# A change to a kernel

A Trainium2 kernel in raw Bass. Each change is traced through the code before it is run; then its result is given, and at the end why.

## The inputs

From the reference program:

~~~python
D_MODEL = 1024
BATCH = 1
SEQ = 1024
DEPTH = 1
PLE_DIM = 256
GRID_W = 64
H_DIFF = 4
DH_DIFF = 64
DV_DIFF = 2 * DH_DIFF
H_NA = 8
DH_NA = 64
WIN_R = 8
WIN_C = 16
N_BUCKETS = 32
MAX_DIST = 128
Q_BLOCK = 128
W_A = H_DIFF * DV_DIFF
W_B = H_NA * DH_NA
D_MIX = W_A + W_B
SPLITS = (
    2 * H_DIFF * DH_DIFF,
    2 * H_DIFF * DH_DIFF,
    W_A,
    W_A,
    W_B,
    W_B,
    W_B,
    W_B,
)
D_IN = sum(SPLITS)
EPS = 1e-6
NEG = -1e30
_first_inputs = first_inputs
_narrow_inputs = first_inputs
DEPTH_2 = 2
SSM_GROUP = 16
N_GROUPS = D_MODEL // SSM_GROUP
SSM_STATE = 64
DT_MIN = 1e-3
DT_MAX = 1e-1
N_HEADS = 8
QK_NOPE = 128
QK_ROPE = 64
V_HEAD = 128
Q_LORA = 384
KV_LORA = 256
ROPE_THETA = 10000.0
SM_SCALE = (QK_NOPE + QK_ROPE) ** -0.5
NEG_INF = -1e30
D_FF = 4 * D_MODEL
N_A_LAYERS = DEPTH_2 // 2
N_B_LAYERS = DEPTH_2 - N_A_LAYERS
DN_ALPHA = (2 * DEPTH_2) ** 0.25
DN_BETA = (8 * DEPTH_2) ** -0.25
LN_EPS = 1e-5
RMS_EPS = 1e-6
_drawn_inputs = setup_inputs
def setup_inputs(seed=0):
    out = dict(first_inputs(seed))
    for name, value in second_inputs(seed + 1).items():
        if name != "x":
            out[name + "_2"] = value
    return out
def setup_inputs(seed=0):
    import zlib
    import numpy as np
    out = dict(_drawn_inputs(seed))
    spreads = {}
    factors = {'ssm_lam_re_2': 8.0,
     'ssm_lam_im_2': 2.829,
     'ssm_log_dt_2': 2.872,
     'ssm_b_re_2': 3.937,
     'ssm_b_im_2': 3.941,
     'ssm_c_re_2': 4.003,
     'ssm_c_im_2': 3.935,
     'kv_norm_g_2': 8.0,
     'q_norm_g_2': 8.0}
    for name, (base, spread) in spreads.items():
        noise = np.random.default_rng([zlib.crc32(name.encode()), seed]).standard_normal(out[name].shape)
        drawn = base * np.exp(spread * noise) if base else spread * noise
        out[name] = __import__('jax').numpy.asarray(drawn.astype(out[name].dtype))
    for name, factor in factors.items():
        out[name] = (out[name] * factor).astype(out[name].dtype)
    return out
~~~

## The kernel

This version passes the check below. Parts that the changes do not touch are left out, as marked.

~~~python
from contextlib import ExitStack
import numpy as np
import concourse.bass as bass
from concourse import mybir
F32 = mybir.dt.float32
F32R = mybir.dt.float32r
I32 = mybir.dt.int32
ALU = mybir.AluOpType
ACT = mybir.ActivationFunctionType
AX_X = mybir.AxisListType.X
P = 128
SEQ = 1024
D = 1024
NT = SEQ // P
KT = D // P
HALF = 512
CH = 256
# ... lines 18 to 25 left out
PLE = 256
N_GROUPS, GCH, NST = 64, 16, 64
PAIRS = N_GROUPS // 2
CL = 8
NCHK = SEQ // CL
N_HEADS, NOPE, ROPE, VH = 8, 128, 64, 128
Q_LORA, KV_LORA = 384, 256
# ... lines 33 to 48 left out
    def at(self, *idx):
        return Pair(self.hi[idx], self.lo[idx])
# ... lines 51 to 56 left out
def stay_awake(nc, chip, bank, count, col=0):
# ... lines 58 to 61 left out
        self.nc, self.ctx, self.count = nc, ctx, 0
        self.ps = ctx.enter_context(nc.psum_tensor("banks", [P, 8, HALF], F32))
        self.held = nc.alloc_semaphore(name="held")
        self.ident = self.at("ident", 206, [P, P])
# ... lines 66 to 68 left out
    def at(self, name, kb, shape, dt=F32):
        self.count += 1
        return self.nc.alloc_sbuf_tensor_at(f"{name}_{self.count}", shape, dt, offset=int(BASE + kb * KB))
# ... lines 72 to 75 left out
def sems(nc, ctx, prefix, names):
    made = [nc.alloc_semaphore(name=f"{prefix}_{n}") for n in names.split()]
    USED.extend(made)
    return made
def recycle(nc, keep=()):
# ... lines 81 to 86 left out
class RowNorm:
    def __init__(self, nc, chip, tag, gain, shift, x, dst=None, banks=(4, 5, 6, 7)):
        self.nc, self.chip, self.x, self.dst, self.banks = nc, chip, x, dst, banks
# ... lines 90 to 95 left out
        self.landed, self.stat, self.var, self.cen, self.root, self.scaled, self.done = sems(
            nc, None, tag, "landed stat var cen root scaled done")
# ... lines 98 to 102 left out
        for dst, src in zip((self.gtile, self.btile), self.params):
            sp.dma_start(dst[:, :], row_bcast(src)).then_inc(self.landed, 16)
    def centre(self, dve, j, src=None):
        v, x = self.nc.vector, self.x
        src = x[:, j, :] if src is None else src
# ... lines 108 to 167 left out
class Stream:
    def __init__(self, nc, chip, ctx, tag, kb, kt, cols, sources, per=1):
        self.nc, self.kt, self.cols, self.sources, self.per = nc, kt, cols, sources, per
# ... lines 171 to 177 left out
        self.landed, self.hi, self.split = sems(nc, ctx, tag, "landed hi split")
        self.begun = False
    def load(self, eng, n, first=False):
        if not first:
            eng.wait_ge(self.split, n)
        for dst, src in self.sources(self.raw, n):
# ... lines 184 to 196 left out
    def do_split(self, pool, n, b, done=None):
        nc, buf = self.nc, self.bufs[b]
        pool.wait_ge(self.landed, (n + 1) * (16 * self.per))
        if done:
            pool.wait_ge(done[0], done[1])
            pool.sem_inc(self.held, 1)
        nc.gpsimd.tensor_copy(buf.hi[:, :, :], self.raw[:, :, :]).then_inc(self.hi, 1)
        pool.wait_ge(self.hi, n + 1)
        per = max(1, self.kt // 4)
        for k in range(0, self.kt, per):
            hi, lo, raw = (t[:, k:k + per, :] for t in (buf.hi, buf.lo, self.raw))
            ins = nc.gpsimd.tensor_tensor(lo, raw, f32(hi), ALU.subtract)
        ins.then_inc(self.split, 1)
# ... lines 210 to 215 left out
class InPlaceStream:
# ... lines 217 to 221 left out
        self.landed, self.hi, self.split = sems(nc, None, tag, "landed hi split")
        self.begun = False
    def load(self, eng, n, first=False):
        if not first:
            eng.wait_ge(self.landed, 16 * self.per * n)
        for dst, src in self.sources(self.raws[n % 2], n):
# ... lines 228 to 235 left out
    def do_split(self, pool, n):
        nc, buf, raw = self.nc, self.bufs[n % 2], self.raws[n % 2]
        pool.wait_ge(self.landed, (n + 1) * (16 * self.per))
        nc.gpsimd.tensor_copy(buf.hi[:, :, :], raw[:, :, :]).then_inc(self.hi, 1)
        pool.wait_ge(self.hi, n + 1)
        nc.gpsimd.tensor_tensor(buf.lo[:, :, :], raw[:, :, :], f32(buf.hi[:, :, :]), ALU.subtract).then_inc(self.split, 1)
class Mixers:
    def __init__(self, nc, chip, io):
        self.nc, self.chip, self.io = nc, chip, io
        at = chip.at
# ... lines 246 to 250 left out
        self.at = at("probsT", 120, [P, 2, SEQ])
# ... lines 252 to 265 left out
        def take(shape):
            n = int(np.prod(shape))
            first = [next(cols) for _ in range(n)][0]
# ... lines 269 to 288 left out
UNITS = [(kind, n) for n in range(4) for kind in "DN"]
# ... lines 290 to 292 left out
def column_block(u):
    kind, n = UNITS[u]
    return n if kind == "D" else H_DIFF + n
def stage_mixers(nc, chip, io, ws, x1, x_rows):
# ... lines 297 to 311 left out
        rows = chip.ps[:, 4, :] if UNITS[u][0] == "D" else m.yu[:, 4 * q:4 * q + 4, :].rearrange("p n i -> p (n i)")
# ... lines 313 to 315 left out
    with ExitStack() as ctx:
# ... lines 317 to 322 left out
        (s_whi, s_split, s_p, s_pe, s_sq, s_red, s_rp, s_qn, s_qt, s_qh, s_ql) = sems(
            nc, ctx, "mxp", "whi split p pe sq red rp qn qt qh ql")
# ... lines 325 to 339 left out
        def columns(c):
            kind, n = UNITS[c // 2]
            first = (0 if kind == "D" else 4 * HALF) + (2 * HALF if c % 2 else 0) + n * P
# ... lines 343 to 422 left out
        def _(pool):
            def split(piece):
                c, k = piece // 4, 2 * (piece % 4)
                w, src = m.w[c % 2], m.raw[:, k:k + 2, :]
# ... lines 427 to 531 left out
        def _(pe):
# ... lines 533 to 564 left out
            def scores(g):
# ... lines 566 to 569 left out
                if kind_of(g) == "D":
                    parts = [(h * HALF, HALF, h) for h in range(2)]
                    first = 0
                else:
                    first, n, _ = grid_keys(t)
# ... lines 575 to 613 left out
            def values(g):
# ... lines 615 to 624 left out
                else:
                    first, n, _ = grid_keys(t)
# ... lines 627 to 632 left out
            def out_transposes(u, q):
# ... lines 634 to 641 left out
                for n in range(4):
                    src = m.yu[:, 4 * q + n, :] if UNITS[u][0] == "D" else m.vz[:, u % 2, 4 * q + n, P:2 * P]
# ... lines 644 to 719 left out
        def _(act):
# ... lines 721 to 732 left out
            def taken(n):
                u, b, j = n // (2 * NT), (n // NT) % 2, n % NT
                act.wait_ge(s_p, n + 1)
                src = chip.ps[:, 6, 0:CH]
# ... lines 737 to 783 left out
            def out_hi(u, q):
# ... lines 785 to 788 left out
                if u < NU - 1:
                    if q == 0 and u:
                        act.wait_ge(s_yd, 32 * u)
                    dst = m.yst.hi[:, :]
                else:
                    dst = m.yt.hi[:, column_block(u), :]
# ... lines 795 to 871 left out
        def _(dve):
# ... lines 873 to 901 left out
            def biased(g):
                u, t = g // NT, g % NT
                dense, n = kind_of(g) == "D", UNITS[u][1]
                first, blocks, row = grid_keys(t)
# ... lines 906 to 948 left out
            def evacuate(g):
                dve.wait_ge(s_t, 2 * g + 2)
                dst = m.at[:, g % 2, HALF:SEQ] if kind_of(g) == "D" else m.at[:, 1, 0:HALF]
# ... lines 952 to 1080 left out
    ws = Stream(nc, chip, None, tag + "w", (raw, first, second, third), KT, CH,
                lambda raw, n: [(raw[:, :, :], w_v[:, :, order[n] * CH:(order[n] + 1) * CH])])
# ... lines 1083 to 1085 left out
        low, last = min(a, c), abs(a - c) // size
# ... lines 1087 to 1089 left out
    ws.bufs[0], ws.bufs[2] = (Pair(bufs[0][n], bufs[1][n]) for n in range(2))
    ws.both = Pair(*both)
# ... lines 1092 to 1102 left out
        self.nc, self.chip, self.ws, self.rows, self.x, self.x_scale, self.norm = nc, chip, ws, rows, x, x_scale, norm
# ... lines 1104 to 1188 left out
S5_PB = 4
class S5:
    def __init__(self, chip):
        self.chip = chip
        at = chip.at
        self.rot = [at(f"rot{c}", 160 + 16 * c, [P, PAIRS, NCHK]) for c in range(2)]
        self.ap = [at(f"a_powers{c}", 192 + 1.125 * c, [P, PAIRS, CL + 1]) for c in range(2)]
        self.apr = [at(f"a_powers_back{c}", 194.25 + c, [P, PAIRS, CL]) for c in range(2)]
        self.bb = [at(f"b_bar{c}", 196.25 + 2 * c, [P, PAIRS, GCH]) for c in range(2)]
        self.c = [at(f"c{c}", 200.25 + 2 * c, [P, PAIRS, GCH]) for c in range(2)]
        self.d = at("d", 204.25, [GCH, N_GROUPS])
        kept = [at(f"small{n}", 204.5 + 0.125 * n, [P, PAIRS]) for n in range(8)]
        self.mag8, self.co, self.s1, self.t0, self.t1, self.t2, self.ur, self.ui = kept
        self.braw = [at(f"b_raw{c}", 120 + 2 * c, [P, PAIRS, GCH]) for c in range(2)]
        self.cdup = [at(f"c_nat{c}", 124 + 4 * c, [P, 8, P]) for c in range(2)]
        self.bt = [at(f"b_tmp{n}", 132 + 2 * n, [P, PAIRS, GCH]) for n in range(2)]
# ... lines 1205 to 1233 stand in the diff
        sp.dma_start(self.ldt[:, :], row_bcast(io["ssm_log_dt_2"])).then_inc(self.landed, 16)
        for c, name in enumerate(("ssm_b_re_2", "ssm_b_im_2")):
            sp.dma_start(self.braw[c][:, :, :], io[name].rearrange("(a q) s c -> (q s) a c", q=2)).then_inc(self.landed, 16)
        for c, name in enumerate(("ssm_c_re_2", "ssm_c_im_2")):
            for h in range(2):
# ... lines 1239 to 1242 left out
def stage_mixer_product(nc, chip, io, ws, yt, x, xt, pt, t, then):
    chunks = D // CH
# ... lines 1245 to 1247 left out
    with ExitStack() as ctx:
        s_mm, s_ev, s_tr, s_v, s_e, s_ap, s_bb, s_cc, s_p, s_pn, s_ph, s_pl, s_t, s_hi, s_lo = sems(
# ... lines 1250 to 1264 left out
        def _(sp):
            ws.load(sp, 1)
            t.load(sp, io)
            sp.dma_start(pn[:, :, :], p_rows[:, 0:NT // 2, :]).then_inc(s_p, 16)
            ws.load(sp, 2)
            sp.wait_ge(s_pn, 2)
            sp.dma_start(pn[:, :, :], p_rows[:, NT // 2:NT, :]).then_inc(s_p, 16)
            ws.load(sp, 3)
# ... lines 1273 to 1278 stand in the diff
            ws.do_split(pool, 2, 2)
            ws.do_split(pool, 3, 0, (s_mm, NT))
# ... lines 1281 to 1288 stand in the diff
                for b in range(4):
                    last = nc.tensor.transpose(chip.ps[:, bank, b * P:(b + 1) * P], t.cdup[c][:, 4 * n + b, :],
                                               chip.ident[:, :])
                last.then_inc(s_tr, 1)
            def embeddings(i):
# ... lines 1294 to 1312 left out
            for u in range(narrow):
# ... lines 1314 to 1318 left out
                tile(chip.ps[:, u % 4, 0:CH], n, n, j).then_inc(s_mm, 1)
                if u == 5:
                    pe.wait_ge(t.landed, 160)
                    for c in range(2):
                        nc.tensor.transpose(chip.ps[:, 4, c * PAIRS:(c + 1) * PAIRS], t.lam_n[c][:, :],
                                            chip.ident[0:PAIRS, 0:PAIRS]).then_inc(s_tr, 1)
# ... lines 1325 to 1328 left out
                if u == 9:
                    pe.wait_ge(s_p, 16)
# ... lines 1331 to 1336 left out
                if u == 13:
                    pe.wait_ge(s_p, 32)
# ... lines 1339 to 1342 left out
            pe.wait_ge(ws.split, chunks)
            for j in range(NT):
# ... lines 1345 to 1349 left out
                last.then_inc(s_mm, 1)
# ... lines 1351 to 1357 left out
        def _(act):
            def output_rows(c, n):
                act.wait_ge(s_tr, 3 + 2 * c + n)
                src = chip.ps[:, (5, 6, 7, 4)[2 * c + n], :].rearrange("p (a q c) -> p a q c", q=2, c=GCH)
                for h in range(2):
                    rows = slice(NST * h, NST * h + NST)
                    nc.scalar.activation(t.c[c][rows, n * 16:(n + 1) * 16, :], src[rows, :, h, :], ACT.Copy).then_inc(s_cc, 1)
# ... lines 1365 to 1389 left out
        def _(dve):
# ... lines 1391 to 1426 left out
            def tt(out, a, b, op):
                link(nc.vector.tensor_tensor(out, a, b, op))
# ... lines 1429 to 1482 left out
            dve.sem_inc(s_bb, 1)
            while lows[0] < NT:
                turn()
def rotations(nc, dve, t, tmp, s_rot, between):
# ... lines 1487 to 1492 left out
    def tt(out, a, b, op):
        link(nc.vector.tensor_tensor(out, a, b, op))
# ... lines 1495 to 1506 left out
    for k in range(7):
        n = 1 << k
        pairs = min(PAIRS, 512 // n)
# ... lines 1510 to 1522 left out
def stage_gated_embedding(nc, chip, io, ws, xt, pt, x, t):
    KP = PLE // P
    chunks = D // CH
    with ExitStack() as ctx:
        s_mm, s_sig, s_pr, s_ev, s_rot = sems(nc, ctx, "ge", "mm sig pr ev rot")
        sig = chip.at("gate", 96, [P, 2, CH])
        tmp = [chip.at(f"rot_tmp{n}", 98 + 2 * n, [P, 512]) for n in range(2)]
        block = ctx.enter_context(nc.Block())
# ... lines 1531 to 1544 stand in the diff
                pe.wait_ge(ws.split, n + 1)
                for j in range(NT):
                    u = n * NT + j
                    if u >= 4:
                        pe.wait_ge(s_ev, u - 3)
                    for src, k0, kn, bank in ((xt, 0, KT, 2 * (u % 4)), (pt, KT, KP, 2 * (u % 4) + 1)):
# ... lines 1551 to 1553 left out
                    last.then_inc(s_mm, 1)
            pe.wait_ge(s_ev, chunks * NT - 3)
            stay_awake(nc, chip, 0, 9)
        @block.scalar
        def _(act):
            for u in range(chunks * NT):
                act.wait_ge(s_mm, u + 1)
# ... lines 1561 to 1564 left out
        def _(dve):
# ... lines 1566 to 1575 left out
            def between():
                calls[0] += 1
                if calls[0] % 4 == 0 and tiles[0] < chunks * NT:
                    gated()
            rotations(nc, dve, t, tmp, s_rot, between)
            while tiles[0] < chunks * NT:
                gated()
def stage_s5(nc, chip, io, t, x, y, then):
# ... lines 1584 to 1602 stand in the diff
        hs = [chip.at(f"hs{n}", 146.5 + 2 * n, [P, PB, NCHK]) for n in range(4)]
        diag = chip.at("diag", 154.5, [GCH, N_GROUPS, GCH])
        bbs = [[chip.at(f"bbs{e}{c}", 158.5 + e / 2 + c / 4, [P, PB, GCH]) for c in range(2)] for e in range(2)]
        block = ctx.enter_context(nc.Block())
        def pairs(z, b):
# ... lines 1608 to 1613 stand in the diff
                if b >= 2:
                    sp.wait_ge(s_y, b - 1)
# ... lines 1616 to 1655 stand in the diff
            def tokens(b):
                pe.wait_ge(s_xb, b + 1)
                if b:
                    pe.wait_ge(s_ptc, 2 * b)
                for gg in range(GB):
                    last = nc.tensor.transpose(chip.ps[:, 4 + gg // 4, (gg % 4) * P:(gg % 4 + 1) * P],
                                               xb[:, gg, :, :].rearrange("p j c -> p (j c)"), chip.ident[:, :])
# ... lines 1663 to 1678 stand in the diff
                pe.wait_ge(s_uc, 2 * b + 2)
                if b:
                    pe.wait_ge(s_sr, 6 * b - 1)
                for c in range(2):
                    for gg in range(GB):
# ... lines 1684 to 1687 left out
                last.then_inc(s_s, 1)
            def kernels(b):
                pe.wait_ge(s_q, 2 * b + 2)
                pe.wait_ge(s_bb, 2 * b + 2)
                if b:
                    pe.wait_ge(s_ke, b)
# ... lines 1694 to 1700 left out
                if b == 0:
                    pe.wait_ge(s_z, 3)
# ... lines 1703 to 1707 left out
                last.then_inc(s_kt, 1)
            def outputs(b):
                pe.wait_ge(s_tm, 128 * (b + 1))
                pe.wait_ge(s_h, 4 * b + 4)
                if b:
                    pe.wait_ge(s_g, 2 * b)
                else:
                    pe.wait_ge(s_hw, 4)
# ... lines 1716 to 1726 left out
                last.then_inc(s_y, 1)
# ... lines 1728 to 1750 left out
        def _(act):
            def by_chunk(b):
                if b:
                    act.wait_ge(s_ut, b)
                nc.scalar.activation(xb[:, :, :, :].rearrange("p g j c -> p j g c"),
                                     x[:, :, b * P:(b + 1) * P].rearrange("p j (g c) -> p j g c", c=GCH),
                                     ACT.Copy).then_inc(s_xb, 1)
            def tokens_out(b):
                act.wait_ge(s_ut, b + 1)
                if b >= 3:
                    act.wait_ge(s_y, b - 2)
                for n in range(2):
                    nc.scalar.activation(u[b % 3][:, 4 * n:4 * n + 4, :].rearrange("p g n -> p (g n)"),
                                         chip.ps[:, 4 + n, :], ACT.Copy).then_inc(s_uc, 1)
            def in_matrix_out(b):
                act.wait_ge(s_pt, b + 1)
                if b:
                    act.wait_ge(s_s, b)
                for c in range(2):
                    nc.scalar.activation(pt[c][:, :, :].rearrange("p a n -> p (a n)"), chip.ps[:, (4 if b else 0) + c, :],
                                         ACT.Copy).then_inc(s_ptc, 1)
            def in_columns(b):
                if b >= 2:
                    act.wait_ge(s_kt, b - 1)
# ... lines 1775 to 1785 stand in the diff
                    act.wait_ge(s_tm, 128 * b)
                nc.scalar.activation(kt[:, :, :].rearrange("p (a h) n -> p h a n", h=2),
                                     chip.ps[0:GCH, 2:4, :].rearrange("p h (a n) -> p h a n", n=P),
                                     ACT.Copy).then_inc(s_ke, 1)
            def gelu(b):
                act.wait_ge(s_y, b + 1)
                for n in range(2):
                    dst = y[:, :, b * P:(b + 1) * P].rearrange("p j (a h c) -> p h a j c", h=2, c=GCH)[:, n]
                    nc.scalar.activation(dst, chip.ps[:, n, :].rearrange("p (a j c) -> p a j c", a=PB, c=GCH),
                                         ACT.Gelu_apprx_tanh).then_inc(s_g, 1)
            by_chunk(0)
            in_matrix_out(0)
# ... lines 1798 to 1809 stand in the diff
                    gelu(b - 1)
                if b + 2 < NB:
                    tokens_out(b + 2)
                if b + 3 < NB:
                    by_chunk(b + 3)
# ... lines 1815 to 1821 stand in the diff
        def _(dve):
            def turned(b):
                dve.wait_ge(s_s, b + 1)
                r0, r1 = (pairs(z, b) for z in t.rot)
                S = [chip.ps[:, 6 + c, :].rearrange("p (a n) -> p a n", a=PB) for c in range(2)]
                w = [z[:, :, :] for z in tmp]
                nc.vector.tensor_tensor(w[0], S[0], r0, ALU.mult).then_inc(s_sr, 1)
                nc.vector.tensor_tensor(w[1], S[1], r1, ALU.mult).then_inc(s_sr, 1)
                dve.wait_ge(s_sr, 6 * b + 2)
                nc.vector.tensor_tensor(g[0][:, :, :], w[0], w[1], ALU.subtract).then_inc(s_sr, 1)
                dve.wait_ge(s_sr, 6 * b + 3)
                nc.vector.tensor_tensor(w[0], S[1], r0, ALU.mult).then_inc(s_sr, 1)
                nc.vector.tensor_tensor(w[1], S[0], r1, ALU.mult).then_inc(s_sr, 1)
# ... lines 1835 to 1847 stand in the diff
                if b:
                    dve.wait_ge(s_y, b)
                r0, r1 = (pairs(z, b)[:, :, 0:m] for z in t.rot)
                h0, h1 = (z[:, :, 0:m] for z in ht)
                out = [z[:, :, 1:NCHK] for z in hs]
                nc.vector.tensor_tensor(out[0], h0, r0, ALU.mult).then_inc(s_h, 1)
                nc.vector.tensor_tensor(out[1], h1, r1, ALU.mult).then_inc(s_h, 1)
# ... lines 1855 to 1872 stand in the diff
                turned_back(b)
class GatedStream(Stream):
    def __init__(self, nc, chip, io):
        w = io["ssm_w_glu_2"].rearrange("(k p) n -> p k n", p=P)
# ... lines 1877 to 1880 left out
    def load_ahead(self, sp):
        for dst, src in self.sources(self.ahead, 0):
            sp.dma_start(dst, src).then_inc(self.landed, 16)
# ... lines 1884 to 1891 left out
def stage_glu(nc, block, chip, ws, y, yt, gt, then):
    with ExitStack() as ctx:
        s_mm, s_sig, s_pr, s_hi, s_lo, s_t, s_thi, s_tlo = sems(nc, ctx, "glu", "mm sig pr hi lo t thi tlo")
# ... lines 1895 to 1915 left out
        def _(pe):
# ... lines 1917 to 1927 left out
            def unit(b, u, h):
# ... lines 1929 to 1931 left out
                last.then_inc(s_mm, 1)
# ... lines 1933 to 1936 left out
            for h in range(2):
# ... lines 1938 to 1943 left out
                last.then_inc(s_mm, 1)
# ... lines 1945 to 2011 left out
class HiddenWeights:
# ... lines 2013 to 2017 left out
        self.landed, self.hi, self.split = sems(nc, None, tag, "landed hi split")
    def load(self, sp, n, b, first=False):
# ... lines 2020 to 2022 left out
    def do_split(self, pool, n, b):
        buf, raw = self.bufs[b], self.raws[b]
        pool.wait_ge(self.landed, (n + 1) * 16)
        pool.sem_inc(self.held, 1)
        self.nc.gpsimd.tensor_copy(buf.hi[:, :, :], raw[:, :, :]).then_inc(self.hi, 1)
        pool.wait_ge(self.hi, n + 1)
        for k in range(0, KT, 2):
            ins = self.nc.gpsimd.tensor_tensor(buf.lo[:, k:k + 2, :], raw[:, k:k + 2, :], f32(buf.hi[:, k:k + 2, :]),
                                               ALU.subtract)
        ins.then_inc(self.split, 1)
class TermWeights:
# ... lines 2034 to 2037 left out
        self.nc, self.held, self.chunks = nc, chip.held, D_FF // FB - 2
# ... lines 2039 to 2043 left out
        self.landed, self.hi, self.split = sems(nc, None, tag, "landed hi split")
# ... lines 2045 to 2076 left out
    def do_split(self, pool, n, b):
        buf = self.bufs[b]
        pool.wait_ge(self.landed, (n + 1) * 16)
        self.nc.gpsimd.tensor_copy(buf.hi[:, :, :], self.raw[:, :, :]).then_inc(self.hi, 1)
        pool.wait_ge(self.hi, self.TERMS * self.chunks + b + 1)
        for c in range(4):
            cols = slice(c * CH, (c + 1) * CH)
            ins = self.nc.gpsimd.tensor_tensor(buf.lo[:, :, cols], self.raw[:, :, cols], f32(buf.hi[:, :, cols]), ALU.subtract)
        ins.then_inc(self.split, 1)
def stage_mlp(nc, block, chip, tag, product, w1, w2, xt, x, at1, at2, norm, store=None, latent=None, heads=None):
    first = product.norm
    NB = D_FF // FB
# ... lines 2089 to 2091 left out
    with ExitStack() as ctx:
# ... lines 2093 to 2412 left out
        def _(dve):
# ... lines 2414 to 2513 left out
            def summed(j):
# ... lines 2515 to 2546 left out
class Latents:
# ... lines 2548 to 2550 left out
        at = chip.at
        self.nc, self.chip, self.io, self.rows = nc, chip, io, rows
# ... lines 2553 to 2571 left out
        self.landed = sems(nc, None, "latld", "kv q small")
# ... lines 2573 to 2575 left out
        self.made, self.squared, self.even, self.rooted, self.scaled = (
            sems(nc, None, f"lat{name}", "kv q") for name in ("made", "squared", "even", "rooted", "scaled"))
# ... lines 2578 to 2581 left out
        io = self.io
# ... lines 2583 to 2588 left out
    def do_split(self, pool, m):
        pool.wait_ge(self.landed[m], 16)
        self.nc.gpsimd.tensor_copy(self.w[m].hi[:, :, :], self.raw[m][:, :, :]).then_inc(self.whi[m], 1)
        self.low_parts(pool, m)
# ... lines 2593 to 2666 left out
        for n, (a, by) in enumerate(((x1, cos), (x2, sin), (x1, sin), (x2, cos))):
# ... lines 2668 to 2730 left out
        for m, (wave, by) in enumerate(((self.cos, 1.0), (self.cos, 1.0), (self.sin, -1.0), (self.sin, 1.0))):
# ... lines 2732 to 2751 left out
class HeadWeights:
# ... lines 2753 to 2759 left out
        self.landed, self.hi, self.split = sems(nc, None, "hw", "landed hi split")
# ... lines 2761 to 2764 left out
        for n, at in enumerate((NOPE + 32, NOPE)):
            sp.dma_start(self.raw[1][:, :, qw + 32 * n:qw + 32 * n + 32],
                         self.wq[:, :, h * qw + at:h * qw + at + 32]).then_inc(self.landed, 16)
    def do_split(self, pool, h):
        pool.wait_ge(self.landed, h * 64 + 64)
        for n in range(2):
            self.nc.gpsimd.tensor_copy(self.w[n].hi[:, :, :], self.raw[n][:, :, :]).then_inc(self.hi, 1)
            pool.wait_ge(self.hi, h * 2 + n + 1)
            self.nc.gpsimd.tensor_tensor(self.w[n].lo[:, :, :], self.raw[n][:, :, :], f32(self.w[n].hi[:, :, :]),
                                         ALU.subtract).then_inc(self.split, 1)
class ValueWeights:
    def __init__(self, nc, chip, io, kb):
        self.nc = nc
        self.wkv = io["kv_w_b_2"].rearrange("(k p) n -> p k n", p=P)
        shape = [P, KV_LORA // P, 2, VH]
        self.w, self.raw = chip.pair("vwp", kb, shape), chip.at("vw", kb + 2, shape)
        self.landed, self.hi, self.split = sems(nc, None, "vw", "landed hi split")
# ... lines 2782 to 2785 left out
    def do_split(self, pool, p):
        pool.wait_ge(self.landed, p * 32 + 32)
        self.nc.gpsimd.tensor_copy(self.w.hi[:, :, :, :], self.raw[:, :, :, :]).then_inc(self.hi, 1)
        pool.wait_ge(self.hi, p + 1)
        self.nc.gpsimd.tensor_tensor(self.w.lo[:, :, :, :], self.raw[:, :, :, :], f32(self.w.hi[:, :, :, :]),
                                     ALU.subtract).then_inc(self.split, 1)
    def at(self, k):
        return Pair(*(t[:, k, :, :].rearrange("p a n -> p (a n)") for t in (self.w.hi, self.w.lo)))
def stage_attention(nc, block, chip, io, latent, heads, ot, product):
    KQ, KV = Q_LORA // P, KV_LORA // P
    cqt, kropet, wp = latent.cqt, latent.kropet, heads.w
    with ExitStack() as ctx:
# ... lines 2798 to 2802 left out
        kt = chip.pair("kt", 16, [P, SEQ])
# ... lines 2804 to 2808 left out
        pt = chip.at("pt", 52, [P, 2, SEQ])
# ... lines 2810 to 2812 left out
        rows = chip.at("rows", 62, [P, 2, VH])
# ... lines 2814 to 3076 left out
def build(nc, io):
    with ExitStack() as ctx:
        chip = Chip(nc, ctx)
        x_rows = io["x"].rearrange("(p j) d -> p j d", j=NT)
        x = chip.at("x1", 64, [P, NT, D])
        ws = product_stream(nc, chip, "wo", io["w_out"], 96, (0, 1, 3, 2), 144, 160, 176)
        yt = stage_mixers(nc, chip, io, ws, x, x_rows)
        xt = chip.pair("x1t", 0, [P, KT, SEQ])
        pt = chip.pair("pt", 104, [P, PLE // P, SEQ])
        t5 = S5(chip)
# ... lines 3087 to 3090 left out
        ws = GatedStream(nc, chip, io)
        stage_s5(nc, chip, io, t5, x, y5, ws)
        recycle(nc, keep=(ws.landed, ws.hi, ws.split))
# ... lines 3094 to 3100 left out
        ht = chip.pair("h1t", 0, [P, KT, SEQ])
        product = Product(nc, chip, "so", so, gt, x, ALPHA, normed("n6", "ln_mix", 0, dst=ht), gated)
        after = chip.pair("h2t", 0, [P, KT, SEQ])
# ... lines 3104 to 3108 left out
        ht = chip.pair("h3t", 96, [P, KT, SEQ])
# ... lines 3110 to 3134 left out
def kernel(**inputs):
# ... lines 3136 to 3138 left out
    arrays, io = {}, {}
# ... lines 3140 to 3143 left out
        io[name] = nc.dram_tensor(f"in_{name}", a.shape, mybir.dt.from_np(a.dtype), kind="ExternalInput").ap()
# ... lines 3145 to 3148 left out
        io[name] = io[name][0]
    io["p"] = io["p"][0, 0]
    for name in ("q_norm_a", "k_norm_a", "q_norm_b", "k_norm_b"):
        io[name] = io[name].rearrange("a d -> d a")
    for name in ("lam_q1", "lam_k1", "lam_q2", "lam_k2"):
        io[name] = io[name].unsqueeze(0)
    io["s_bvec"] = nc.dram_tensor("bias_by_distance", (H_DIFF, 2048), F32, kind="Internal").ap()
# ... lines 3156 to 3161 stand in the diff
    r = _run(nc, [arrays], core_ids=[0])
    return r.results[0]["out"].reshape(1, SEQ, D)
~~~

## The check

Each version is built for the chip and then run in the instruction-level simulator with its race detector on. The run must end, and the outputs must be finite and agree with the reference within bounds. A version can fail by a data race, a semaphore race, a deadlock, NaN or inf, wrong values, a read of memory that it has not written, or a refusal by the build. The simulator fills memory that was never written with NaN and refuses most reads of bytes that still belong to an earlier tile.

## Change 1, to the kernel above

~~~diff
--- before.py
+++ after.py
@@ -1205,29 +1205,55 @@
         self.lam_n = [at(f"lam_nat{c}", 136 + c / 2, [PAIRS, P]) for c in range(2)]
         self.ldt = at("log_dt", 137, [P, N_GROUPS])
         self.small = [at(f"brief{n}", 138 + 0.125 * n, [P, PAIRS]) for n in range(14)]
-        self.early = [[at(f"early{e}{c}", -12 + 4 * e + 2 * c, [P, S5_PB, CL, GCH]) for c in range(2)] for e in range(2)]
-        self.first = at("p_first", 102, [P, S5_PB, CL, GCH])
+        self.early = [at(f"early{e}", -14 + 4 * e, [P, 2, S5_PB, CL, GCH]) for e in range(2)]
+        self.first = at("p_first", -6, [P, S5_PB, CL, GCH])
         self.bsum = at("b_sum", -4, [P, PAIRS, GCH])
         self.ardif = at("a_difference_back", -2, [P, PAIRS, CL])
-        self.landed, self.made = sems(chip.nc, None, "t5", "landed made")
-    def in_factors(self, n, b):
-        rows = slice(b * S5_PB, (b + 1) * S5_PB)
-        left, right = (self.bsum, self.bb[0], self.bb[1])[n], (self.apr[0], self.ardif, self.apr[1])[n]
-        shape = [P, S5_PB, CL, GCH]
-        return left[:, rows, :].unsqueeze(2).to_broadcast(shape), right[:, rows, :].unsqueeze(3).to_broadcast(shape)
-    def early_products(self, pool):
+        self.csum = at("c_sum", 123.5, [P, PAIRS, GCH])
+        self.pw = [at(f"pwtmp{n}", 125.5 + 2.25 * n, [P, S5_PB, CL + 1, GCH]) for n in range(3)]
+        self.adif = at("a_difference", 132.25, [P, PAIRS, CL + 1])
+        self.landed, self.made, self.kept, self.summed, self.k = sems(chip.nc, None, "t5", "landed made kept summed k")
+    COPIES = 2 * CL
+    ORDER = (2, 3, 4, 5, 6, 7, 0, 1)
+    def in_sums(self, pool):
         tt = self.chip.nc.gpsimd.tensor_tensor
+        pool.wait_ge(self.made, self.COPIES)
         tt(self.ardif[:, :, :], self.apr[1][:, :, :], self.apr[0][:, :, :], ALU.subtract).then_inc(self.made, 1)
         tt(self.bsum[:, :, :], self.bb[0][:, :, :], self.bb[1][:, :, :], ALU.add).then_inc(self.made, 1)
-        pool.wait_ge(self.made, 1)
+        pool.wait_ge(self.made, self.COPIES + 1)
         tt(self.apr[1][:, :, :], self.apr[0][:, :, :], self.apr[1][:, :, :], ALU.add).then_inc(self.made, 1)
-        for e in range(2):
-            pool.wait_ge(self.made, 3 + 5 * e)
-            for n, dst in enumerate((self.first, self.early[e][1], self.early[e][0])):
-                tt(dst[:, :, :, :], *self.in_factors(n, e), ALU.mult).then_inc(self.made, 1)
-            pool.wait_ge(self.made, 3 + 5 * e + 3)
-            for dst, op in zip(self.early[e], (ALU.subtract, ALU.add)):
-                tt(dst[:, :, :, :], self.first[:, :, :, :], dst[:, :, :, :], op).then_inc(self.made, 1)
+    def in_made(self, i):
+        return self.COPIES + 3 + 5 * (i + 1)
+    def in_products(self, pool, i):
+        tt, b, dst = self.chip.nc.gpsimd.tensor_tensor, self.ORDER[i], self.early[i % 2]
+        rows, shape = slice(b * S5_PB, (b + 1) * S5_PB), [P, S5_PB, CL, GCH]
+        if i >= 2:
+            pool.wait_ge(self.kept, 16 * (i - 1))
+        pool.wait_ge(self.made, self.in_made(i - 1))
+        for out, left, right in ((self.first[:, :, :, :], self.bsum, self.apr[0]), (dst[:, 1], self.bb[0], self.ardif),
+                                 (dst[:, 0], self.bb[1], self.apr[1])):
+            tt(out, left[:, rows, :].unsqueeze(2).to_broadcast(shape), right[:, rows, :].unsqueeze(3).to_broadcast(shape),
+               ALU.mult).then_inc(self.made, 1)
+        pool.wait_ge(self.made, self.in_made(i) - 2)
+        for c, op in enumerate((ALU.subtract, ALU.add)):
+            tt(dst[:, c], self.first[:, :, :, :], dst[:, c], op).then_inc(self.made, 1)
+    def keep(self, sp, i, io):
+        sp.wait_ge(self.made, self.in_made(i))
+        sp.dma_start(io["s_turns"][self.ORDER[i]], self.early[i % 2][:, :, :, :, :].rearrange(
+            "p e a j c -> p (e a j c)")).then_inc(self.kept, 16)
+    def out_sums(self, pool):
+        tt = self.chip.nc.gpsimd.tensor_tensor
+        tt(self.adif[:, :, :], self.ap[1][:, :, :], self.ap[0][:, :, :], ALU.subtract).then_inc(self.summed, 1)
+        tt(self.csum[:, :, :], self.c[0][:, :, :], self.c[1][:, :, :], ALU.add).then_inc(self.summed, 1)
+        pool.wait_ge(self.summed, 1)
+        tt(self.ap[1][:, :, :], self.ap[0][:, :, :], self.ap[1][:, :, :], ALU.add).then_inc(self.summed, 1)
+    def out_products(self, pool, b):
+        rows, shape = slice(b * S5_PB, (b + 1) * S5_PB), [P, S5_PB, CL + 1, GCH]
+        pool.wait_ge(self.summed, 3)
+        for out, left, right in zip(self.pw, (self.csum, self.c[0], self.c[1]), (self.ap[0], self.adif, self.ap[1])):
+            self.chip.nc.gpsimd.tensor_tensor(
+                out[:, :, :, :], left[:, rows, :].unsqueeze(2).to_broadcast(shape),
+                right[:, rows, :].unsqueeze(3).to_broadcast(shape), ALU.mult).then_inc(self.k, 1)
     def load(self, sp, io):
         for c, name in enumerate(("ssm_lam_re_2", "ssm_lam_im_2")):
             sp.dma_start(self.lam_n[c][:, :], io[name].rearrange("(a q) s -> a (q s)", q=2)).then_inc(self.landed, 16)
@@ -1273,6 +1299,8 @@
             sp.wait_ge(s_bb, 1)
             sp.wait_ge(s_tr, 6)
             then.load(sp, 0, first=True)
+            for i in range(5):
+                t.keep(sp, i, io)
         @block.gpsimd
         def _(pool):
             ws.do_split(pool, 1, 1)
@@ -1281,8 +1309,12 @@
             pool.wait_ge(s_ap, 1)
             for c in range(2):
                 for j in range(CL):
-                    nc.gpsimd.tensor_copy(t.apr[c][:, :, j:j + 1], t.ap[c][:, :, CL - 1 - j:CL - j])
+                    nc.gpsimd.tensor_copy(t.apr[c][:, :, j:j + 1], t.ap[c][:, :, CL - 1 - j:CL - j]).then_inc(t.made, 1)
             then.do_split(pool, 0)
+            pool.wait_ge(s_bb, 1)
+            t.in_sums(pool)
+            for i in range(5):
+                t.in_products(pool, i)
         @block.tensor
         def _(pe):
             def output_rows(c, n, bank):
@@ -1531,14 +1563,20 @@
         @block.sync
         def _(sp):
             ws.load(sp, 1)
+            t.keep(sp, 5, io)
             for n in range(2, chunks):
                 sp.wait_ge(s_mm, NT * (n - 1))
                 ws.load(sp, n)
         @block.gpsimd
         def _(pool):
-            for n in range(1, chunks):
+            ws.do_split(pool, 1)
+            for i in range(5, NT):
+                t.in_products(pool, i)
+            for n in range(2, chunks):
                 ws.do_split(pool, n)
-            t.early_products(pool)
+            pool.wait_ge(s_mm, NT * (chunks - 1))
+            t.out_sums(pool)
+            t.out_products(pool, 0)
         @block.tensor
         def _(pe):
             for n in range(chunks):
@@ -1584,19 +1622,15 @@
     NB, PB, GB = 8, S5_PB, 8
     n1 = CL + 1
     with ExitStack() as ctx:
-        (s_z, s_q, s_k, s_p, s_pt, s_ptc, s_kt, s_ke, s_dec, s_tm, s_xb, s_ut, s_uc, s_s, s_h, s_hw, s_y, s_g, s_bb,
-         s_sc, s_sr, s_sum) = sems(nc, ctx, "s5", "z q k p pt ptc kt ke dec tm xb ut uc s h hw y g bb sc sr sum")
+        (s_z, s_q, s_p, s_pt, s_ptc, s_kt, s_ke, s_tm, s_xb, s_ut, s_uc, s_s, s_h, s_hw, s_y, s_g, s_bb, s_sc,
+         s_sr) = sems(nc, ctx, "s5", "z q p pt ptc kt ke tm xb ut uc s h hw y g bb sc sr")
         u = [chip.at(f"u{e}", 32 + 4 * e, [P, GB, NCHK]) for e in range(3)]
         tm = [chip.at(f"tm{e}", 44 + 4 * e, [P, GB, P]) for e in range(2)]
         g = [chip.at(f"g{c}", 52 + 2 * c, [P, PB, NCHK]) for c in range(2)]
         ht = [chip.at(f"ht{c}", 56 + 2 * c, [P, PB, NCHK]) for c in range(2)]
         tmp = [chip.at(f"s5tmp{n}", 60 + 2 * n, [P, PB, NCHK]) for n in range(2)]
         q = [[chip.at(f"q{e}{c}", 96 + 4.5 * e + 2.25 * c, [P, PB, n1, GCH]) for c in range(2)] for e in range(3)]
-        p = [[chip.at(f"p{e}{n}", 109.5 + 6 * e + 2 * n, [P, PB, CL, GCH]) for n in range(3)] for e in range(2)]
-        csum = chip.at("c_sum", 123.5, [P, PAIRS, GCH])
-        decay = [chip.at(f"decay{e}", kb, [P, PB, NCHK]) for e, kb in enumerate((-14, 121.5))]
-        pw = [chip.at(f"pwtmp{n}", 125.5 + 2.25 * n, [P, PB, n1, GCH]) for n in range(3)]
-        adif = chip.at("a_difference", 132.25, [P, PAIRS, n1])
+        p = [chip.at(f"p{e}", 109.5 + 4 * e, [P, 2, PB, CL, GCH]) for e in range(2)]
         pt = [chip.at(f"pt{c}", 134.5 + 2 * c, [P, PB, P]) for c in range(2)]
         kt = chip.at("kt", 138.5, [GCH, GB, P])
         xb = chip.at("xb", 142.5, [P, GB, CL, GCH])
@@ -1608,6 +1642,13 @@
             return z[:, b * PB:(b + 1) * PB, :]
         @block.sync
         def _(sp):
+            def turns(b):
+                if b >= 4:
+                    sp.wait_ge(s_pt, b - 1)
+                sp.dma_start(p[b % 2][:, :, :, :, :].rearrange("p e a j c -> p (e a j c)"), io["s_turns"][b]).then_inc(s_p, 16)
+            sp.wait_ge(t.kept, 96)
+            turns(2)
+            turns(3)
             sp.wait_ge(s_z, 2)
             for b in range(NB):
                 sp.wait_ge(s_ke, b + 1)
@@ -1616,40 +1657,25 @@
                 for j in range(CL):
                     sp.dma_start(tm[b % 2][GCH * j:GCH * j + GCH, :, GCH * j:P],
                                  kt[:, :, 0:P - GCH * j]).then_inc(s_tm, 16)
+                if b + 4 < NB:
+                    turns(b + 4)
                 if b == NB - 2:
                     sp.wait_ge(s_h, 4 * (NB // 2))
                     then.load_ahead(sp)
         @block.gpsimd
         def _(pool):
-            def in_products(b):
-                if b >= 4:
-                    pool.wait_ge(s_pt, b - 1)
-                made = 5 * (b - 2)
-                for n in range(3):
-                    nc.gpsimd.tensor_tensor(p[b % 2][n][:, :, :, :], *t.in_factors(n, b), ALU.mult).then_inc(s_p, 1)
-                pool.wait_ge(s_p, made + 3)
-                for n, op in ((2, ALU.subtract), (1, ALU.add)):
-                    nc.gpsimd.tensor_tensor(p[b % 2][n][:, :, :, :], p[b % 2][0][:, :, :, :], p[b % 2][n][:, :, :, :],
-                                            op).then_inc(s_p, 1)
             def out_products(b):
                 if b:
                     pool.wait_ge(s_q, 2 * b)
-                else:
-                    pool.wait_ge(s_sum, 3)
-                cs = [pairs(z, b).unsqueeze(2).to_broadcast([P, PB, n1, GCH]) for z in (csum, t.c[0], t.c[1])]
-                ap = [pairs(z, b).unsqueeze(3).to_broadcast([P, PB, n1, GCH]) for z in (t.ap[0], adif, t.ap[1])]
-                for n in range(3):
-                    nc.gpsimd.tensor_tensor(pw[n][:, :, :, :], cs[n], ap[n], ALU.mult).then_inc(s_k, 1)
+                    t.out_products(pool, b)
                 if b >= 3:
                     pool.wait_ge(s_y, b - 2)
-                pool.wait_ge(s_k, 3 * b + 3)
+                pool.wait_ge(t.k, 3 * b + 3)
                 for c, (n, op) in enumerate(((2, ALU.subtract), (1, ALU.add))):
-                    nc.gpsimd.tensor_tensor(q[b % 3][c][:, :, :, :], pw[0][:, :, :, :], pw[n][:, :, :, :],
+                    nc.gpsimd.tensor_tensor(q[b % 3][c][:, :, :, :], t.pw[0][:, :, :, :], t.pw[n][:, :, :, :],
                                             op).then_inc(s_q, 1)
             for b in range(NB):
                 out_products(b)
-                if b + 2 < NB:
-                    in_products(b + 2)
             then.split_ahead(pool, (s_h, 4 * NB))
         @block.tensor
         def _(pe):
@@ -1663,16 +1689,16 @@
                 last.then_inc(s_ut, 1)
             def in_matrix(b):
                 if b < 2:
-                    pe.wait_ge(t.made, 8 + 5 * b)
+                    pe.wait_ge(t.made, t.in_made(6 + b))
                 else:
-                    pe.wait_ge(s_p, 5 * (b - 1))
+                    pe.wait_ge(s_p, 16 * (b - 1))
                 if b:
                     pe.wait_ge(s_uc, 2 * b + 2)
-                src = t.early[b] if b < 2 else (p[b % 2][2], p[b % 2][1])
+                src = t.early[b] if b < 2 else p[b % 2]
                 for c in range(2):
                     for a in range(PB):
                         last = nc.tensor.transpose(chip.ps[:, (4 if b else 0) + c, a * P:(a + 1) * P],
-                                                   src[c][:, a, :, :].rearrange("p j c -> p (j c)"), chip.ident[:, :])
+                                                   src[:, c, a, :, :].rearrange("p j c -> p (j c)"), chip.ident[:, :])
                 last.then_inc(s_pt, 1)
             def chunk_states(b):
                 pe.wait_ge(s_ptc, 2 * b + 2)
@@ -1775,11 +1801,6 @@
                 for c in range(2):
                     nc.scalar.activation(bbs[b % 2][c][:, :, :], pairs(t.bb[c], b), ACT.Copy,
                                          scale=(1.0, -1.0)[c]).then_inc(s_bb, 1)
-            def decays(b):
-                if b >= 2:
-                    act.wait_ge(s_sc, 2 * b - 2)
-                nc.scalar.activation(decay[b % 2][:, :, 1:NCHK], t.mag8[:, b * PB:(b + 1) * PB].unsqueeze(2).to_broadcast(
-                    [P, PB, NCHK - 1]), ACT.Copy).then_inc(s_dec, 1)
             def kernels_out(b):
                 act.wait_ge(s_kt, b + 1)
                 if b:
@@ -1798,12 +1819,10 @@
             tokens_out(0)
             in_columns(0)
             by_chunk(1)
-            decays(0)
             tokens_out(1)
             by_chunk(2)
             in_matrix_out(1)
             in_columns(1)
-            decays(1)
             kernels_out(0)
             for b in range(NB + 1):
                 if b:
@@ -1815,7 +1834,6 @@
                 if b + 2 < NB:
                     in_matrix_out(b + 2)
                     in_columns(b + 2)
-                    decays(b + 2)
                 if b + 1 < NB:
                     kernels_out(b + 1)
         @block.vector
@@ -1835,13 +1853,13 @@
                 dve.wait_ge(s_sr, 6 * b + 5)
                 nc.vector.tensor_tensor(g[1][:, :, :], w[0], w[1], ALU.add).then_inc(s_sr, 1)
             def scanned(b):
-                dve.wait_ge(s_dec, b + 1)
-                if b < 2:
-                    dve.wait_ge(s_hw, 6)
                 for c in range(2):
                     dve.wait_ge(s_sr, 6 * b + 3 + 3 * c)
-                    nc.vector.tensor_tensor_scan(*(z[:, :, :].rearrange("p a n -> p (a n)") for z in (ht[c], decay[b % 2], g[c])),
-                                                 0.0, ALU.mult, ALU.add).then_inc(s_sc, 1)
+                    for a in range(PB):
+                        n = b * PB + a
+                        last = nc.vector.tensor_tensor_scan(ht[c][:, a, :], t.mag8[:, n:n + 1].to_broadcast([P, NCHK]),
+                                                            g[c][:, a, :], 0.0, ALU.mult, ALU.add)
+                    last.then_inc(s_sc, 1)
             def turned_back(b):
                 m = NCHK - 1
                 dve.wait_ge(s_sc, 2 * b + 2)
@@ -1855,18 +1873,12 @@
                 nc.vector.tensor_tensor(out[2], h0, r1, ALU.mult).then_inc(s_h, 1)
                 nc.vector.scalar_tensor_tensor(out[3], h1, -1.0, r0, ALU.mult, ALU.mult).then_inc(s_h, 1)
                 dve.wait_ge(s_h, 4 * b + 4)
-            nc.vector.tensor_tensor(adif[:, :, :], t.ap[1][:, :, :], t.ap[0][:, :, :], ALU.subtract).then_inc(s_sum, 1)
-            nc.vector.tensor_tensor(csum[:, :, :], t.c[0][:, :, :], t.c[1][:, :, :], ALU.add).then_inc(s_sum, 1)
-            dve.wait_ge(s_sum, 1)
-            nc.vector.tensor_tensor(t.ap[1][:, :, :], t.ap[0][:, :, :], t.ap[1][:, :, :], ALU.add).then_inc(s_sum, 1)
             for e in range(2):
                 nc.vector.memset(tm[e][:, :, :], 0.0).then_inc(s_z, 1)
             nc.vector.tensor_tensor(diag[:, :, :], chip.ident[0:GCH, 0:GCH].unsqueeze(1).to_broadcast([GCH, N_GROUPS, GCH]),
                                     t.d[:, :].unsqueeze(2).to_broadcast([GCH, N_GROUPS, GCH]), ALU.mult).then_inc(s_z, 1)
             for n in range(4):
                 nc.vector.memset(hs[n][:, :, 0:1], 0.0).then_inc(s_hw, 1)
-            for e in range(2):
-                nc.vector.memset(decay[e][:, :, 0:1], 0.0).then_inc(s_hw, 1)
             for b in range(NB):
                 turned(b)
                 scanned(b)
@@ -3156,6 +3168,7 @@
     io["s_strip"] = nc.dram_tensor("bias_strips", (H_DIFF, P, STRIP_W), F32, kind="Internal").ap()
     io["s_edge"] = nc.dram_tensor("grid_strips", (H_NA, P, 14 * GRID_W), F32, kind="Internal").ap()
     io["s_yt"] = nc.dram_tensor("mixed_transposed", (D // P, 2, P, SEQ), F32, kind="Internal").ap()
+    io["s_turns"] = nc.dram_tensor("state_inputs", (8, P, 1024), F32, kind="Internal").ap()
     io["s_rpb"] = nc.dram_tensor("padded_rpb", (H_NA * 15, 127), F32, kind="Internal").ap()
     io["out"] = nc.dram_tensor("out", (SEQ, D), F32, kind="ExternalOutput").ap()
     build(nc, io)
~~~

### Trace

1. Hunks in order.
 - `S5.__init__`: `early` becomes two 4 KiB tiles at -14 and -10, `first` moves to -6, and `csum`, `pw`, `adif` move in from `stage_s5`. Semaphores `kept`, `summed`, `k` are new.
 - New methods: `in_sums`, `in_made`, `in_products`, `keep` (DMA to `s_turns`), `out_sums`, `out_products`.
 - `stage_mixer_product`: sync runs `keep` 0 to 4. Pool adds an increment of `t.made` to 16 copies, then `in_sums` and `in_products` 0 to 4.
 - `stage_gated_embedding`: sync runs `keep(5)`; pool runs products 5 to 7, then `out_sums` and `out_products(0)`.
 - `stage_s5`: `p` is loaded by DMA from `s_turns` under `s_p`, pool's in-products go, `in_matrix` changes its waits and slices, and the decay tiles with `s_dec` go. The scans become one per pair. The `s_sum`, `s_k` and two `s_hw` memset groups go.
 - `kernel`: DRAM tensor `s_turns` of shape (8, P, 1024).

2. Layout. One `early` tile is 2*4*8*16*4 = 4096 B, so they occupy -14..-10 and -10..-6. `first` is 2 KiB at -6..-4, `bsum` 2 KiB at -4..-2, `ardif` 1 KiB at -2..-1. None overlap. `csum` is 123.5..125.5, `pw` ends at 132.25, and `adif` ends at 133.375. The `p` tiles are 109.5..113.5 and 113.5..117.5, clear of `q` (96..109.5). A row of `s_turns` has 2*4*8*16 = 1024 elements, which matches the DMA.

3. Do the counts on `made` agree? 16 copies give 16. `ardif` gives 17, `bsum` 18, and the new `apr[1]` 19. `in_made(-1)` = 16+3+0 = 19 and `in_made(0)` = 24. Product 0 waits for 19, its three multiplies reach 22 = `in_made(0) - 2`, and its last two reach 24. For i=4 the wait is 39 and the end is 44; for i=7, 54 and 59. `pe.wait_ge(t.made, t.in_made(6 + b))` asks for 54 and 59, and those products are `ORDER[6]` = 0 in `early[0]` and `ORDER[7]` = 1 in `early[1]`. The counts agree.

4. Is the arithmetic unchanged? The old slot 1 was `bb[0]*ardif` and slot 0 was `bb[1]*apr[1]`, then `first - slot0` and `first + slot1`. The new code does this with `dst[:, 1]`, `dst[:, 0]` and subtract/add in c order. PE's `src[:, c, a, :, :]` picks the same data. Overwriting `apr[1]` waits for 17, after `ardif` has read it. Values hold.

5. Inputs of the products: `pool.wait_ge(s_bb, 1)` follows the visible `dve.sem_inc(s_bb, 1)`. Whether DVE has drained before that sequencer increment lies in left-out lines.

6. Reuse of `early` in the first block. Sync's `keep(0)` waits for `made` 24 and issues a DMA adding 16 to `kept`. `keep(1)` waits for `made` 29 and issues another on the same semaphore. Does anything make `keep(1)` wait for `keep(0)` to land? `in_products(1)` has no `kept` wait, since `if i >= 2` is false; `keep` itself waits only for `made`. So both can be in flight. Product 2 then does `pool.wait_ge(self.kept, 16)` before overwriting `early[0]`. The Trainium skill (DMA: Bandwidth & Descriptors) states that each of up to 16 engines adds 1 on its own, and that two in-flight DMAs sharing a semaphore let early completions of the second fill the count for the first. Thus 16 may be, for example, 12 from `keep(0)` and 4 from `keep(1)`, with four engines still reading `early[0]`. Being on the same queue does not order them. This wait can be met by different increments.

7. Later trips: product 3 waits for 32 while `keep(2)` may be out, and product 4 for 48 with `keep(3)` out. Each has the same form. Product 5 waits for 64 with `keep(4)` possibly pending, product 6 for 80, product 7 for 96. Only the last covers every increment made.

8. Loads in `stage_s5`. `sp.wait_ge(t.kept, 96)` equals all six DMAs, so the DRAM data is there. Then `turns(2)` and `turns(3)` are issued back to back: for b < 4 there is no wait inside, and both add 16 to `s_p`. PE's `in_matrix(2)` waits `s_p` >= 16 and transposes `p[0]`. Nothing between the two DMAs orders their completions, so this wait too is open to `turns(3)`'s increments while part of `p[0]` is still unwritten. Here concurrency needs no unlucky pool timing. `turns(4)` waits for `s_pt` 3, after `in_matrix(2)`, yet `in_matrix(3)` waits for 32 and may count increments of `turns(4)`.

9. Does the surrounding code live with such waits? `InPlaceStream.load` waits `self.landed` at `16 * self.per * n` before issuing load n. The `pn` reload waits `s_pn` 2. The ten `t.load` DMAs are met by one full count of 160. Those forms keep partial counts from being ambiguous; the new ones lack any equivalent.

10. The scans. Each pair now starts at 0.0, so its first state is g, as a zero decay column gave. `mag8[:, n:n+1]` is broadcast with 128 elements against `ht[c][:, a, :]` of 128. n runs 0..3 for b=0 and 28..31 for b=7. The last scan of each c raises `s_sc`, giving 2 per block, and `turned_back` waits for 2b+2. The removed `s_hw` 5 and 6 had only the removed wait for 6; `outputs(0)` waits for 4, which the `hs` memsets give.

11. Out-products: `summed` reaches 3 and `k` 3 in the gated stage. In S5, b=0 skips the products and waits `t.k` 3; b=1 waits `s_q` 2, makes three more, and waits for 6. That agrees. The area 123.5..133.4 during the gated stage is protected by `s_mm` 24; which stream buffer lies there is in left-out lines. A recycling of `kept` between the first two stages would also be in left-out lines.

12. Weighing. Counts, values and layout hold. The shared-semaphore waits on `kept` (first block) and `s_p` (S5) do not: increments of two unordered DMAs can meet them. The first met is the `kept` wait of 16 in product 2, and the surest is `s_p` 16. The data overlap in `early[0]` or `p[0]` is the consequence, but the ambiguous wait comes first. The forecast is a semaphore race.

Verdict before the run: it fails with a semaphore race (chance of passing: 17 in 100).

### Result

The version failed with a semaphore race.

~~~text
SemaphoreRace: SP (I-10417) increments semaphore 187:t5_kept from 16 to 32 and is not ordered after Pool (I-10491)'s wait for it >= 16, which can be met by SP (I-10415) (incremented it to 16) and also by this update: on hardware the wait may pass after either.
~~~

## Trying a fix

Step 6 found it: I-10415 is `keep(0)`, I-10417 is `keep(1)`, and I-10491 is product 2's wait for `t5_kept` >= 16. Step 8's back-to-back `turns` repeat the slip on `s_p`. Each DMA must wait for its predecessors' full count.

~~~diff
--- before.py
+++ after.py
@@ -1240,4 +1240,6 @@
     def keep(self, sp, i, io):
         sp.wait_ge(self.made, self.in_made(i))
+        if i:
+            sp.wait_ge(self.kept, 16 * i)
         sp.dma_start(io["s_turns"][self.ORDER[i]], self.early[i % 2][:, :, :, :, :].rearrange(
             "p e a j c -> p (e a j c)")).then_inc(self.kept, 16)
@@ -1646,4 +1648,6 @@
                 if b >= 4:
                     sp.wait_ge(s_pt, b - 1)
+                if b > 2:
+                    sp.wait_ge(s_p, 16 * (b - 2))
                 sp.dma_start(p[b % 2][:, :, :, :, :].rearrange("p e a j c -> p (e a j c)"), io["s_turns"][b]).then_inc(s_p, 16)
             sp.wait_ge(t.kept, 96)
~~~

Every later increment of `kept` or `s_p` now follows the increments that an earlier wait counts. The new waits ask only for DMAs already issued on sync, so they add no cycle: `keep(5)` asks for 80, `turns(7)` for 80. No tile moves. The remaining risk is a fault the race hid, likely in left-out lines: what occupies -14 to -1 and 123.5 to 133.4 in the earlier stages, or whether `rotations` reads `ap[1]`. A pass is favoured. Chance of passing: 77 in 100.

The patched version passed the check.

The pass bears out the cause on `kept`; the patched version was not run on a chip. It cures the fault, but gives up overlap: `keep(1)` now waits for `keep(0)` to land, and `turns(3)` for `turns(2)`. "Each DMA must wait" is too strong: one semaphore per slot, with the awaited counts recast, would also do. The `s_p` hunk was not run alone. The forecast's remaining risks were guesses at left-out lines.

## Why change 1 failed

The rule comes from the Trainium skill (DMA: Bandwidth & Descriptors): each engine posts its own +1, so a count shows which transfers landed only where no increment that it does not count can help to fill it. Before the change, Pool's own instructions raised `s_p` and no DMA stored `early`. A chip could overwrite `early[0]` while it is still being stored, sending wrong numbers to `s_turns` (not run).

The trace in hindsight. The forecast was right. Step 6 decided it. Step 9 is false in "the new ones lack any equivalent": product 7's wait and `sp.wait_ge(t.kept, 96)` ask for all six stores, 6 × 16 = 96, as step 7 itself found for product 7. Step 8's second fault, on `s_p`, stood in the failing code but the message did not reach it; the patched version orders those loads too. Step 9's ten loads rest partly on left-out lines. Steps 5 and 11 left doubts, on the `s_bb` increment, the stream buffer and a recycling of `kept`; the patched version keeps those lines, and its pass settles them for the checker only.

To carry over. When several DMAs raise one semaphore, check for each wait for at least a count that every increment it does not count is ordered after the wait or after the increments that it counts; if one is ordered after neither, the count does not show which transfer landed.
